# A change to a kernel

A Trainium2 kernel in raw Bass. Each change is traced through the code before it is run; then its result is given, and at the end why.

## The inputs

From the reference program:

~~~python
D_MODEL = 1024
BATCH = 1
SEQ = 1024
DEPTH = 2
GRID_W = 64
CTX_LEN = 256
HEAD_DIM = 64
EPS = 1e-6
NEG_INF = -1e30
A_HEADS = 8
A_KV_HEADS = 2
A_GROUP = A_HEADS // A_KV_HEADS
A_WINDOW = 128
A_BLOCK = 128
A_WIDTH = A_HEADS * HEAD_DIM
A_KV_WIDTH = A_KV_HEADS * HEAD_DIM
ROPE_BASE = 10000.0
B_GROUPS = 4
B_WIDTH = B_GROUPS * HEAD_DIM
CONV_W = 3
R_HEADS = 4
R_WIDTH = R_HEADS * HEAD_DIM
R_CHUNK = 128
F_GROUPS = 4
F_WIDTH = F_GROUPS * HEAD_DIM
N_BRANCH = 4
IN_NAMES = ("a_q", "a_k", "a_v", "a_z", "b_u", "b_b", "b_c", "b_z", "r_q", "r_k", "r_v", "r_z", "f_u", "f_z", "merge")
IN_SIZES = (A_WIDTH, A_KV_WIDTH, A_KV_WIDTH, A_WIDTH, B_WIDTH, B_WIDTH, B_WIDTH, B_WIDTH,
            R_WIDTH, R_WIDTH, R_WIDTH, R_WIDTH, F_WIDTH, F_WIDTH, N_BRANCH * D_MODEL)
IN_WIDTH = sum(IN_SIZES)
CTX_KV_NAMES = ("a_k", "a_v", "r_k", "r_v")
kernel_name = "hybrid_gated_branch_diffusion_trunk"
_drawn_inputs = setup_inputs
def setup_inputs(seed: int = 0) -> dict:
    key = jax.random.key(seed)
    ks = jax.random.split(key, 18)
    f32 = jnp.float32
    def nrm(k, shape, scale):
        return jax.random.normal(k, shape, f32) * scale
    decay_base = jnp.log(2.0 ** (5.0 + jnp.arange(R_HEADS, dtype=f32)) - 1.0)
    return {
        "x": nrm(ks[0], (BATCH, SEQ, D_MODEL), 1.0),
        "c": nrm(ks[1], (BATCH, D_MODEL), 1.0),
        "ctx": nrm(ks[2], (BATCH, CTX_LEN, D_MODEL), 1.0),
        "c_ctx": nrm(ks[3], (D_MODEL,), 1.0),
        "w_ada": nrm(ks[4], (DEPTH, D_MODEL, 3 * D_MODEL), 0.5 * D_MODEL ** -0.5),
        "b_ada": nrm(ks[5], (DEPTH, 3 * D_MODEL), 0.02),
        "norm_pre": 1.0 + nrm(ks[6], (DEPTH, D_MODEL), 0.05),
        "norm_post": 1.0 + nrm(ks[7], (DEPTH, D_MODEL), 0.05),
        "w_in": nrm(ks[8], (DEPTH, D_MODEL, IN_WIDTH), D_MODEL ** -0.5),
        "attn_sink": nrm(ks[9], (DEPTH, A_HEADS), 0.5),
        "conv_w": nrm(ks[10], (DEPTH, CONV_W, B_WIDTH), CONV_W ** -0.5),
        "conv_b": nrm(ks[11], (DEPTH, B_WIDTH), 0.02),
        "ret_decay": decay_base + nrm(ks[12], (DEPTH, 2, R_HEADS), 0.1),
        "w_o_attn": nrm(ks[13], (DEPTH, A_WIDTH, D_MODEL), A_WIDTH ** -0.5),
        "w_o_conv": nrm(ks[14], (DEPTH, B_WIDTH, D_MODEL), B_WIDTH ** -0.5),
        "w_o_ret": nrm(ks[15], (DEPTH, R_WIDTH, D_MODEL), R_WIDTH ** -0.5),
        "w_o_fourier": nrm(ks[16], (DEPTH, F_WIDTH, D_MODEL), F_WIDTH ** -0.5),
        "w_out": nrm(ks[17], (DEPTH, D_MODEL, D_MODEL), D_MODEL ** -0.5),
    }
def setup_inputs(seed=0):
    import zlib
    import numpy as np
    out = dict(_drawn_inputs(seed))
    spreads = {}
    factors = {'norm_post': 2.73, 'attn_sink': 8.0, 'conv_b': 8.0}
    for name, (base, spread) in spreads.items():
        noise = np.random.default_rng([zlib.crc32(name.encode()), seed]).standard_normal(out[name].shape)
        drawn = base * np.exp(spread * noise) if base else spread * noise
        out[name] = __import__('jax').numpy.asarray(drawn.astype(out[name].dtype))
    for name, factor in factors.items():
        out[name] = (out[name] * factor).astype(out[name].dtype)
    return out
~~~

## The kernel

This version passes the check below. Parts that the changes do not touch are left out, as marked.

~~~python
from contextlib import ExitStack
import concourse.bass as bass
from concourse import mybir
import numpy as np
F32 = mybir.dt.float32
F32R = mybir.dt.float32r
BF16 = mybir.dt.bfloat16
ALU = mybir.AluOpType
ACT = mybir.ActivationFunctionType
AX = mybir.AxisListType
P = 128
D = 1024
KT = D // P
SEQ = 1024
CTX = 256
DEPTH = 2
GRID_W = 64
HD = 64
# ... lines 19 to 28 left out
A_Q, A_K, A_V, A_Z, B_U, B_B, B_C, B_Z, R_Q, R_K, R_V, R_Z, F_U, F_Z, MERGE = (
    0, 4, 5, 6, 10, 12, 14, 16, 18, 20, 22, 24, 26, 28, 30)
Z_A, Z_B, Z_R, Z_F, ZT = 0, 4, 6, 8, 10
FILL = (R_Z, R_Z + 1, F_Z, F_Z + 1)
# ... lines 33 to 35 left out
        self.layer, self.ctx, self.full = layer, ctx, full
# ... lines 37 to 40 left out
        self.NT = self.T // P
# ... lines 42 to 45 left out
class Count:
    def __init__(self, eng):
        self.eng, self.n, self.i, self.per = eng, {}, None, {}
    def now(self, name, more=0):
        v = self.n.get(name, 0) + more
        if self.i is not None and self.per.get(name):
            return self.i * self.per[name] + v
        return v
    def take(self, name, by=1):
        self.n[name] = self.n.get(name, 0) + by
        return self.now(name)
    def up(self, name, by=1):
        self.n[name] = self.n.get(name, 0) + by
        return by
    def skip(self, name, by):
        self.n[name] = self.n.get(name, 0) + by
    def loop(self, times, body, **per):
        before = dict(self.n)
# ... lines 64 to 108 left out
def trunk(nc, a, out):
    with ExitStack() as ctx:
        def at(name, shape, offset, dt=F32):
            words = int(np.prod(shape[1:])) * (1 if dt != BF16 else 0.5)
            assert SBUF_START + 4 * (offset + words) <= 229368, name
            return nc.alloc_sbuf_tensor_at(name, shape, dt, offset=SBUF_START + 4 * offset)
# ... lines 115 to 121 left out
        W = RAW + 6144
        C = W + 18440
# ... lines 124 to 130 left out
        ident = const("ident", [P, P])
# ... lines 132 to 151 left out
        soft = const("softmax_stats", [P, 4, 4])
# ... lines 153 to 155 left out
        turned = at("rope_turned", [P, SEQ], W + 12288)
# ... lines 157 to 178 left out
        q_last = [at(f"a_q_split_last{n}", [P, 512], place, F32R) for n, place in enumerate(
            (Z + 3584, Z + 4096, Z + 4608, Z + 9728))]
        rope_a = at("rope_a", [P, 2, SEQ], W + 13312)
        kx = at("a_kT", [P, 2, 2, SEQ], W + 4096, F32R)
        vx = at("a_v", [P, 8, 2, 2, HD], W + 8192, F32R)
        prob = at("a_prob", [P, 4, 642], W + 10240)
# ... lines 185 to 190 stand in the diff
        c_u = at("b_u", [P, 2, SEQ], W)
        c_b = at("b_b", [P, 2, SEQ], W + 2048)
        c_cu = at("b_cu", [P, 2, SEQ + 4], W + 4096)
        c_y = at("b_y", [P, 2, SEQ], W + 6400)
# ... lines 195 to 205 left out
        rk_late = at("r_kT_late", [P, 2, CTX], Z + 5120)
# ... lines 207 to 229 left out
        ps = ctx.enter_context(nc.psum_tensor("ps", [P, 8, 512], F32))
        x_mid = nc.dram_tensor("x_mid", (SEQ, D), F32, kind="Internal").ap()
        c_mid = nc.dram_tensor("c_mid", (CTX, D), F32, kind="Internal").ap()
        gate_rows = nc.dram_tensor("gate_rows", (DEPTH, 2, D), F32, kind="Internal").ap()
        names = (
            "act_own", "dve_own",
            "w_high", "w_split", "w_slot", "w_used",
            "const_in", "c_in", "small_in", "gate_out", "x_out", "rope_in", "ret_in", "head_in", "post_in",
            "silu_c", "mod_rows", "mod_saved", "mod_cols", "gate_made", "log_exp", "log_one", "log_ln",
# ... lines 239 to 245 stand in the diff
            "folded", "four", "four_hi", "four_done",
            "gate", "opart_free", "y_hi", "y_split", "tot_done",
            "ada_row", "ada_turned", "ada_col", "gate_cols", "gate_turned", "gate_saved",
            "y_gate", "y_out", "row_in", "out_mean", "out_root", "x_new",
        )
        sem = {n: ctx.enter_context(nc.semaphore(n)) for n in names}
# ... lines 252 to 261 left out
        def pe_goes_on(eng, tally):
            eng.drain().then_inc(ended["pe"], tally.up("ended_pe"))
            tally.skip("ended_act", 1)
            tally.skip("ended_dve", 1)
# ... lines 266 to 294 left out
                return rk_late, rv_late, r_prev_late, r_inc_late, r_kz_late
            return rk, rv, r_prev, r_inc, r_kz
        def new_tokens(p, b):
# ... lines 298 to 311 stand in the diff
            return y_post[:, :, :], x_post[:, :, :]
        def token_tile(p, t):
            if p.late:
# ... lines 315 to 318 left out
        def z_tile(p, tile, count=1):
            return z_pass[p.s][:, 0:p.NB, tile:tile + count, :]
        def fill_bank(p, t):
            return 6 - 2 * (tile_no[p.n, t] % 2)
        def attention_steps(p):
            return [(qb, 2 * pair + hh) for pair in range(HEADS // 2) for qb in range(p.NT) for hh in range(2)]
# ... lines 325 to 329 left out
        def query(h, qb):
            if h < 6:
                return (q_first[:, h, :] if h < 4 else q_next[:, h - 4, :])[:, qb * P:(qb + 1) * P]
# ... lines 333 to 336 left out
        def _(eng):
            tally = Count(eng)
            unit = [0]
            def load(source, shape=None):
                src = source() if callable(source) else source
# ... lines 342 to 347 left out
                if tally.i is not None:
                    eng.sem_inc(sem["w_slot"], 1)
                eng.dma_start(dst, src).then_inc(landed[r], tally.up(f"w_landed{r}", 16))
# ... lines 351 to 414 left out
        def _(eng):
            tally = Count(eng)
            eng.sem_inc(sem["w_split"], tally.up("w_split", RING))
            def low(r):
                eng.wait_ge(sem["w_high"], tally.take("w_high"))
                eng.tensor_tensor(w_lo[:, r, :], raw[:, r, :], w_hi[:, r, :].bitcast(F32),
                                  ALU.subtract).then_inc(sem["w_split"], tally.up("w_split"))
            unit = [0]
            def low_parts(last):
                while unit[0] % RING and unit[0] < last:
                    low(unit[0] % RING)
                    unit[0] += 1
                rounds = (last - unit[0]) // RING
                def body(i):
                    for r in range(RING):
                        low(r)
                if rounds:
                    tally.loop(rounds, body, w_high=RING, w_split=RING)
                    unit[0] += RING * rounds
                while unit[0] < last:
# ... lines 435 to 456 stand in the diff
                    if i == 2:
                        low_parts(first + 2 * R_Z + 6 + LOOK)
                    eng.wait_ge(sem["ret_y"], tally.take("ret_y"))
                    eng.tensor_tensor(r_qx[:, i % 2, :, :], qd[:, :, n * P:(n + 1) * P], xi[:, :, :],
                                      ALU.mult).then_inc(sem["ret_qx"], tally.up("ret_qx"))
            def norm(p):
                if p.late:
                    tally.skip("hT_high", 2 * KT)
                    return
                for b in range(1 if p.kept else 0, p.NB):
                    for k in range(0, KT, 2):
                        eng.wait_ge(sem["hT_high"], tally.take("hT_high"))
                        c = slice(b * p.BW, (b + 1) * p.BW)
                        eng.tensor_tensor(hT[1][:, k, c], n_tmp[:, k % 4, 0:p.BW], hT[0][:, k, c].bitcast(F32),
                                          ALU.subtract).then_inc(sem["hT_low"], tally.up("hT_low"))
                        tally.skip("hT_high", 1)
            first = 0
            for p in passes:
                low_parts(first + LOOK)
# ... lines 476 to 485 left out
        def _(eng):
            tally = Count(eng)
            eng.sem_inc(sem["w_used"], tally.up("w_used", RING))
            eng.sem_inc(sem["ret_y"], tally.up("ret_y", 2))
            tally.skip("w_split", RING)
            unit = [0]
            def mm(dst, lhsT, rhs, start, stop):
                return eng.matmul(dst, lhsT, rhs, start=start, stop=stop)
# ... lines 494 to 513 left out
            def turn_tokens(p, b, k, bank):
# ... lines 515 to 520 left out
                last.then_inc(sem["turned"], tally.up("turned"))
# ... lines 522 to 571 left out
            def turn_values(p, t, before):
# ... lines 573 to 575 left out
                src = buf[raw_no[p.n, t] % 2]
# ... lines 577 to 580 left out
            def attention(p):
                steps = attention_steps(p)
                def window(qb):
                    if p.ctx:
                        return 0, 0
                    return max(qb - 1, 0), min(qb + 1, p.NT - 1) + 1
                def scores(n):
                    qb, h = steps[n]
                    kv, c = h // 4, 2 * (n % 2)
                    lo, hi = window(qb)
                    q = query(h, qb)
                    if n > 1:
                        eng.wait_ge(sem["prob"], tally.take("prob"))
                    if n // 2 % p.NT == 0:
                        eng.wait_ge(sem["sink_col"], tally.take("sink_col"))
                    if hi > lo:
                        L = (hi - lo) * P
                        mm(ps[:, c, 512 - L:512], q, kx[:, kv, 0, lo * P:hi * P], True, False)
                        mm(ps[:, c, 512 - L:512], q, kx[:, kv, 1, lo * P:hi * P], False, False)
                        if lo < qb < hi - 1:
                            mm(ps[:, c, 512 - L:512].rearrange("p (a n) -> p a n", n=P)[:, 0:3:2, :], ident_r[:, :],
                               mask_r[:, :, :], False, True)
                        elif lo < qb:
                            mm(ps[:, c, 512 - L:512 - L + P], ident_r[:, :], mask_r[:, 0, :], False, True)
                        else:
# ... lines 606 to 652 stand in the diff
                    for j in range(2):
                        last = eng.transpose(ps[:, 4 + i, j * P:(j + 1) * P], rk_late[:, j, n * P:(n + 1) * P], ident[:, :])
                    last.then_inc(sem["k_turned"], tally.up("k_turned"))
            def late_states(p):
                for i, n in enumerate(outside_in(p)):
                    eng.wait_ge(sem["kz"], tally.take("kz"))
                    eng.wait_ge(sem["inc_saved"], tally.take("inc_saved"))
                    for h in range(RH):
                        v = rv_late[:, n, h // 2, h % 2 * HD:h % 2 * HD + HD]
                        last = mm(ps[:, 6 + i, h * HD:(h + 1) * HD], r_kz_late[:, i, h, :, :], v, True, True)
                    last.then_inc(sem["inc"], tally.up("inc"))
            def states(p, fill=None):
                order = outside_in(p)
                def turn_keys(i):
                    for j in range(2):
                        last = eng.transpose(ps[:, i % 2, j * P:(j + 1) * P],
                                             rk[:, j, order[i] * P:(order[i] + 1) * P], ident[:, :])
                    last.then_inc(sem["k_turned"], tally.up("k_turned"))
                turn_keys(0)
                for i, n in enumerate(order):
# ... lines 673 to 683 left out
            def retention(p, fill):
                order = outside_in(p)[::-1]
                def scores(i):
                    c = slice(order[i] * P, (order[i] + 1) * P)
                    for h in range(RH):
                        rows = slice(h % 2 * HD, h % 2 * HD + HD)
                        last = mm(ps[:, h % 2, h // 2 * P:(h // 2 + 1) * P], rk[rows, h // 2, c],
                                  qd[rows, h, c], True, True)
                    last.then_inc(sem["sT"], tally.up("sT"))
# ... lines 693 to 857 left out
                eng.wait_ge(sem["prob"], tally.take("prob", 2))
# ... lines 859 to 882 left out
        def _(eng):
# ... lines 884 to 892 left out
            def act(dst, src, func=ACT.Copy, **kw):
                return eng.activation(dst, src, func, **kw)
# ... lines 895 to 905 left out
                eng.dma_start(ident[:, :], a["ident"]).then_inc(sem["const_in"], tally.up("const_in", 16))
# ... lines 907 to 942 left out
            def tokens(p, b):
                src = (a["ctx"][0] if p.ctx else a["x"][0]) if p.layer == 0 else (c_mid if p.ctx else x_mid)
                for t in range(b * p.TB, (b + 1) * p.TB):
                    eng.dma_start(token_tile(p, t), src[t * P:(t + 1) * P, :]).then_inc(x_in[t], tally.up(f"x_in{t}", 16))
# ... lines 947 to 961 left out
            def high(p, b, k):
# ... lines 963 to 973 left out
            def evacuate(p, t, dst, func=ACT.Copy, **kw):
# ... lines 975 to 983 left out
                first = 6 + tile_no[p.n, t] % 2 if p.late else fill_bank(p, t) if t in FILL else 2 * (tile_no[p.n, t] % 2)
                act(dst, banks(first, p), func, **kw).then_inc(sem["proj_out"], tally.up("proj_out"))
            def queries_high(p, t):
                src = buf[raw_no[p.n, A_Q + t] % 2]
# ... lines 988 to 998 left out
            def values_high(p):
                eng.wait_ge(sem["v_turned"], turned_no[p.n, A_V] + 1)
                for b in range(p.NB):
                    eng.activation(vx[:, 4 * b:4 * b + 4, :, 0, :], ps[:, 4 + b, :].rearrange(
                        "p (t k d) -> p t k d", k=2, d=HD), ACT.Copy).then_inc(sem["v_high"], tally.up("v_high"))
# ... lines 1004 to 1016 left out
            def attention(p):
                steps = attention_steps(p)
                def width(qb):
                    return 0 if p.ctx else (3 - (qb == 0) - (qb == p.NT - 1)) * P
                def sink_column(n):
                    h = steps[n][1]
                    act(ps[:, 2 * (n % 2) + 1, CTX:CTX + 1], sink[:, h:h + 1]).then_inc(
                        sem["sink_col"], tally.up("sink_col"))
                def exps(n):
                    qb, h = steps[n]
                    L, c, k = width(qb), 2 * (n % 2), n % 4
                    eng.wait_ge(sem["max"], tally.take("max"))
                    s_view = ps[:, c:c + 2, :].rearrange("p a n -> p (a n)")[:, 512 - L:513 + CTX]
                    eng.activation(prob[:, n % 4, 0:L + CTX + 1], s_view, ACT.Exp, bias=soft[:, k, 0:1], scale=1.0,
                                   accum_out=soft[:, k, 1:2]).then_inc(sem["prob"], tally.up("prob"))
# ... lines 1032 to 1044 stand in the diff
                        eng.wait_ge(sem["out_sum"], tally.now("out_sum"))
                    tally.skip("out_sum", 1)
                    eng.activation(o_low[:, :, :].rearrange("p h n -> p (h n)"), ps[HD:P, 7, :],
                                   ACT.Copy).then_inc(sem["out_low"], tally.up("out_low"))
                eng.activation(kc[:, :, 0, :], kd_c[:, :, :], ACT.Copy).then_inc(sem["act_own"], tally.up("act_own"))
                eng.activation(vc[:, :, :, 0, :], v_c[:, :, :].rearrange("p t (k d) -> p t k d", k=2),
# ... lines 1051 to 1066 stand in the diff
                    act(xi[:, h, :], r_tab[:, 4, :], ACT.Exp, scale=lgd[:, h:h + 1]).then_inc(sem["act_own"], tally.up("act_own"))
                for h in range(RH):
                    act(r_e[:, h, 0, :], r_tab[:, 0, :], ACT.Exp, scale=lg[:, h:h + 1]).then_inc(sem["act_own"], tally.up("act_own"))
                    act(r_e[:, h, 1, :], r_tab[:, 2, :], ACT.Exp, scale=lg[:, RH + h:RH + h + 1]).then_inc(sem["ret_exp"], tally.up("ret_exp"))
            def states(p):
                if p.full:
                    tile_range(p, FILL[0], FILL[0] + 1)
                into, first = ret_store(p)[3], 6 if p.late else 2
                for i, n in enumerate(outside_in(p)):
                    eng.wait_ge(sem["inc"], tally.take("inc"))
                    act(into[:, n, :, :], ps[:, first + i % 2, 0:RH * HD].rearrange("p (h d) -> p h d", h=RH)).then_inc(sem["inc_saved"], tally.up("inc_saved"))
                    if p.full and i == p.NT // 2 - 1:
# ... lines 1079 to 1081 left out
            def retention(p):
                order = outside_in(p)[::-1]
                eng.dma_start(f_bd[:, :], a["dft_head"][p.s].rearrange("p c n -> p (c n)")).then_inc(sem["head_in"], tally.up("head_in", 16))
                def squares(i):
                    eng.wait_ge(sem["ret_mean"], tally.take("ret_mean"))
                    for h in range(RH):
                        if tally.now("ret_square"):
                            eng.wait_ge(sem["ret_square"], tally.now("ret_square"))
                        act(r_sq[:, :], r_y[:, order[i], h, :], ACT.Square,
                            accum_out=r_stat[:, 3, order[i] * RH + h:order[i] * RH + h + 1]).then_inc(
# ... lines 1092 to 1105 left out
                act(r_stat[:, 2, 0:p.NT * RH], r_stat[:, 1, 0:p.NT * RH], ACT.Sqrt).then_inc(sem["ret_root"], tally.up("ret_root"))
# ... lines 1107 to 1113 left out
            def gated_high(p, b):
                for tile, count in BRANCH:
                    src = z_pass[p.s][:, b, tile:tile + count, :]
                    act(yT[1][0][:, tile:tile + count, 0:p.BW], src).then_inc(sem["y_hi"], tally.up("y_hi"))
            def sources(p, b):
                src = (a["ctx"][0] if p.ctx else a["x"][0]) if p.layer == 0 else (c_mid if p.ctx else x_mid)
# ... lines 1120 to 1276 left out
                stage_end(eng, tally, "act")
        @block.vector
        def _(eng):
# ... lines 1280 to 1286 stand in the diff
            tally.skip("w_used__done", RING)
            tally.skip("gate", 2)
            tally.skip("inc_saved", 2)
            tally.skip("ret_y_saved", 2)
            def tt(dst, x, y, op=ALU.mult):
                return eng.tensor_tensor(dst, x, y, op)
            def constants():
                eng.wait_ge(sem["const_in"], tally.take("const_in", 48))
                eng.tensor_copy(ident_r[:, :], ident[:, :]).then_inc(sem["dve_own"], tally.up("dve_own"))
                eng.tensor_copy(mask_r[:, :, :], m_mask[:, :, :]).then_inc(sem["dve_own"], tally.up("dve_own"))
                eng.wait_ge(sem["dve_own"], tally.now("dve_own"))
            def log_gamma(step):
# ... lines 1299 to 1301 left out
                eng.tensor_scalar(lt[:, 1, :], decay[:, :], -1.0, None, ALU.mult).then_inc(sem["dve_own"], tally.up("dve_own"))
                eng.wait_ge(sem["dve_own"], tally.now("dve_own"))
                tt(lt[:, 0, :], decay[:, :], lt[:, 1, :], ALU.max).then_inc(sem["log_one"], tally.up("log_one"))
            def log_gamma_next(step):
                if step == 3:
                    eng.wait_ge(sem["zeta_exp"], tally.take("zeta_exp"))
                    eng.tensor_scalar(zeta[:, :, :], zeta[:, :, :], SCALE, None, ALU.mult).then_inc(sem["dve_own"], tally.up("dve_own"))
# ... lines 1309 to 1317 left out
                tt(lt[:, 4, :], lt[:, 1, :], lt[:, 4, :], ALU.subtract).then_inc(sem["dve_own"], tally.up("dve_own"))
                eng.wait_ge(sem["dve_own"], tally.now("dve_own"))
                eng.reciprocal(lt[:, 5, :], lt[:, 2, :]).then_inc(sem["dve_own"], tally.up("dve_own"))
# ... lines 1321 to 1323 left out
            def log_gamma_last():
# ... lines 1325 to 1329 left out
                tt(lg[:, :], lt[:, 5, :], lt[:, 4, :], ALU.subtract).then_inc(sem["dve_own"], tally.up("dve_own"))
# ... lines 1331 to 1334 left out
            def next_modulation():
# ... lines 1336 to 1345 left out
                for s in range(2):
                    eng.tensor_copy(mod[:, s, 1, :], n_sum[:, s, 0:KT]).then_inc(sem["dve_own"], tally.up("dve_own"))
                    eng.scalar_tensor_tensor(mod[:, s, 0, :], n_sum[:, s, KT:2 * KT], 1.0, gpre[:, :],
                                                  ALU.add, ALU.mult).then_inc(sem["dve_own"], tally.up("dve_own"))
            def modulation(p):
# ... lines 1351 to 1354 left out
                for s in range(2):
                    tt(s4[:, :, 2 + s], sT[:, s, :], s4[:, :, s].bitcast(F32), ALU.subtract).then_inc(sem["dve_own"], tally.up("dve_own"))
# ... lines 1357 to 1368 left out
                for s in range(2):
                    eng.tensor_copy(mod[:, s, 1, :], cols[:, 0:KT, s]).then_inc(sem["dve_own"], tally.up("dve_own"))
                    eng.scalar_tensor_tensor(mod[:, s, 0, :], cols[:, KT:2 * KT, s], 1.0, gpre[:, :],
                                                  ALU.add, ALU.mult).then_inc(sem["dve_own"], tally.up("dve_own"))
                eng.wait_ge(sem["dve_own"], tally.now("dve_own"))
            def mean(p, b):
                at_ = slice(b * p.TB, (b + 1) * p.TB)
                eng.wait_ge(sem["square"], tally.take("square", p.TB))
                eng.tensor_scalar(n_stat[:, 1, at_], n_stat[:, 0, at_], 1.0 / D, EPS, ALU.mult, ALU.add).then_inc(sem["mean"], tally.up("mean"))
            def one_over_root(p, b):
                at_ = slice(b * p.TB, (b + 1) * p.TB)
                eng.wait_ge(sem["root"], tally.take("root"))
                eng.reciprocal(n_stat[:, 0, at_], n_stat[:, 2, at_]).then_inc(sem["dve_own"], tally.up("dve_own"))
                eng.wait_ge(sem["dve_own"], tally.now("dve_own"))
            def scale_tile(p, t):
                eng.tensor_scalar(token_tile(p, t), token_tile(p, t), n_stat[:, 0, t:t + 1], None, ALU.mult).then_inc(sem["normed"], tally.up("normed"))
# ... lines 1385 to 1392 left out
                eng.wait_ge(sem["turned"], tally.take("turned"))
# ... lines 1394 to 1403 left out
            def norm(p):
                for b in range(1 if p.kept else 0, p.NB):
                    c = slice(b * p.BW, (b + 1) * p.BW)
                    def low(k):
                        eng.wait_ge(sem["hT_high"], tally.take("hT_high", 2))
                        tt(hT[1][:, k, c], n_tmp[:, k % 4, 0:p.BW], hT[0][:, k, c].bitcast(F32), ALU.subtract).then_inc(sem["hT_low_odd"], tally.up("hT_low_odd"))
                    for k in range(KT):
                        eng.wait_ge(sem["turned"], tally.take("turned"))
# ... lines 1412 to 1415 left out
                        eng.tensor_scalar(n_tmp[:, k % 4, 0:p.BW], ps[:, k % 4, 0:p.BW], mod[:, p.s, 0, k:k + 1],
                                               mod[:, p.s, 1, k:k + 1], ALU.mult, ALU.add).then_inc(sem["hT_pre"], tally.up("hT_pre"))
# ... lines 1418 to 1425 left out
            def to(p, t, outs, last=True):
                src = buf[raw_no[p.n, t] % 2]
                placed(p, t)
                if not p.ctx:
                    eng.wait_ge(sem["raw_free"], tally.now("raw_free"))
                    eng.stream_shuffle(turned[:, 0:p.T], src[:, 0:p.T], [(i + 16) % 32 for i in range(32)]).then_inc(sem["dve_own"], tally.up("dve_own"))
                    eng.wait_ge(sem["dve_own"], tally.now("dve_own"))
                    table = rope_a if t <= A_K else rope
                    tt(src[:, 0:p.T], src[:, 0:p.T], table[:, 0, :]).then_inc(sem["dve_own"], tally.up("dve_own"))
                    tt(turned[:, 0:p.T], turned[:, 0:p.T], table[:, 1, :]).then_inc(sem["dve_own"], tally.up("dve_own"))
# ... lines 1436 to 1440 left out
            def split_queries(p, t):
                src = buf[raw_no[p.n, A_Q + t] % 2]
                if not p.ctx:
                    to(p, A_Q + t, [], False)
                    tt(src[:, :], src[:, :], turned[:, :], ALU.add).then_inc(sem["q_sum"], tally.up("q_sum"))
# ... lines 1446 to 1461 left out
            def a_keys(p):
# ... lines 1463 to 1466 left out
                key = buf[raw_no[p.n, A_K] % 2]
                to(p, A_K, [(key[:, :], 0, P)], False)
                eng.wait_ge(sem["dve_own"], tally.now("dve_own"))
                for which in range(2):
                    outs = halves(kx[:, 0, which, :], kx[:, 1, which, :])
                    for n, (dst, row, rows) in enumerate(outs):
                        src = key[row:row + rows, :]
                        if which == 0:
                            ins = eng.tensor_copy(dst, src)
                        else:
                            high = kx[row:row + rows, row // HD, 0, :]
# ... lines 1478 to 1481 left out
                for b in range(p.NB):
                    eng.wait_ge(sem["v_high"], tally.take("v_high"))
                    at_ = slice(4 * b, 4 * b + 4)
                    name = "raw_free" if b == p.NB - 1 else "dve_own"
                    tt(vx[:, at_, :, 1, :], ps[:, 4 + b, :].rearrange("p (t k d) -> p t k d", k=2, d=HD),
                       vx[:, at_, :, 0, :].bitcast(F32), ALU.subtract).then_inc(sem[name], tally.up(name))
            def r_keys(p):
# ... lines 1489 to 1492 left out
                for j in range(2):
                    save_values(p, R_V + j, ret_store(p)[1][:, 0:p.NT, j, :])
            def attention(p):
                steps = attention_steps(p)
                def width(qb):
                    return 0 if p.ctx else (3 - (qb == 0) - (qb == p.NT - 1)) * P
                def maximum(n):
                    c = 2 * (n % 2)
                    eng.wait_ge(sem["score"], tally.take("score"))
                    view = ps[:, c:c + 2, :].rearrange("p a n -> p (a n)")[
# ... lines 1503 to 1519 stand in the diff
                        eng.wait_ge(sem["gated"], tally.now("gated", g - 1))
                    for half in range(2):
                        rows = slice(half * HD, half * HD + HD)
                        ins = tt(o_sum[rows, g % 2, :, :], ps[0:HD, 7, :].rearrange("p (h n) -> p h n", h=4)[:, half::2, :],
                                 o_low[:, half::2, :], ALU.add)
                        ins.then_inc(sem["out_sum"], tally.up("out_sum")) if half else ins.then_inc(
                            sem["dve_own"], tally.up("dve_own"))
                eng.wait_ge(sem["a_split_high"], tally.take("a_split_high"))
                tt(kc[:, :, 1, :], kd_c[:, :, :], kc[:, :, 0, :].bitcast(F32), ALU.subtract).then_inc(
# ... lines 1529 to 1548 stand in the diff
                for j in range(2):
                    src = buf[raw_no[p.n, B_C + j] % 2]
                    placed(p, B_C + j)
                    eng.memset(c_cu[:, j, 1:2], 0.0).then_inc(sem["dve_own"], tally.up("dve_own"))
                    eng.memset(c_cu[:, j, 2 + p.T:3 + p.T], 0.0).then_inc(sem["dve_own"], tally.up("dve_own"))
                    tt(c_cu[:, j, 2:2 + p.T], src[:, 0:p.T], c_u[:, j, 0:p.T]).then_inc(sem["raw_free"], tally.up("raw_free"))
# ... lines 1555 to 1557 left out
                    eng.tensor_scalar(y, u[:, 1:1 + p.T], convw[:, j, 0:1], convw[:, j, 3:4], ALU.mult, ALU.add).then_inc(sem["dve_own"], tally.up("dve_own"))
                    eng.wait_ge(sem["dve_own"], tally.now("dve_own"))
                    eng.scalar_tensor_tensor(y, u[:, 2:2 + p.T], convw[:, j, 1:2], y, ALU.mult, ALU.add).then_inc(sem["dve_own"], tally.up("dve_own"))
                    eng.wait_ge(sem["dve_own"], tally.now("dve_own"))
                    eng.scalar_tensor_tensor(y, u[:, 3:3 + p.T], convw[:, j, 2:3], y, ALU.mult, ALU.add).then_inc(sem["dve_own"], tally.up("dve_own"))
# ... lines 1563 to 1565 left out
                for j in range(2):
                    placed(p, B_Z + j)
                    zz = z_tile(p, Z_B + j)[:, :, 0, :]
                    tt(zz, zz, c_y[:, j, 0:p.T].rearrange("p (b n) -> p b n", b=p.NB)).then_inc(sem["dve_own"], tally.up("dve_own"))
# ... lines 1570 to 1576 left out
            def scan(p, d, s):
                rows = slice(d * HD, (d + 1) * HD)
                r_prev, r_inc = ret_store(p)[2:4]
                order = list(range(p.NT))[::-1] if d else list(range(p.NT))
                new = r_prev[rows, order[s + 1], :, :] if s + 1 < p.NT else state_c[rows, :, :]
                for h in range(RH):
                    eng.scalar_tensor_tensor(new[:, h, :], r_prev[rows, order[s], h, :], gch[rows, h:h + 1],
                                             r_inc[rows, order[s], h, :], ALU.mult, ALU.add).then_inc(
# ... lines 1585 to 1611 left out
            def retention(p):
                order = outside_in(p)[::-1]
                def center(i):
# ... lines 1615 to 1617 left out
                    eng.tensor_scalar(r_stat[:, 0, m], r_stat[:, 0, m], 1.0 / HD, None, ALU.mult).then_inc(sem["dve_own"], tally.up("dve_own"))
                    eng.wait_ge(sem["dve_own"], tally.now("dve_own"))
                    tt(r_y[:, n, :, :], r_y[:, n, :, :], r_stat[:, 0, m].unsqueeze(2).to_broadcast([P, RH, HD]),
                       ALU.subtract).then_inc(sem["ret_mean"], tally.up("ret_mean"))
# ... lines 1622 to 1638 left out
                eng.tensor_scalar(r_stat[:, 1, 0:m], r_stat[:, 3, 0:m], 1.0 / HD, EPS, ALU.mult, ALU.add).then_inc(sem["ret_var"], tally.up("ret_var"))
                eng.wait_ge(sem["ret_root"], tally.take("ret_root"))
                eng.reciprocal(r_stat[:, 0, 0:m], r_stat[:, 2, 0:m]).then_inc(sem["dve_own"], tally.up("dve_own"))
                eng.wait_ge(sem["dve_own"], tally.now("dve_own"))
                eng.wait_ge(sem["ret_mean"], tally.now("ret_mean"))
                for b in range(p.NB):
                    g, c = slice(b * p.TB * RH, (b + 1) * p.TB * RH), slice(b * p.TB, (b + 1) * p.TB)
                    y = r_y[:, c, :, :].rearrange("p c h d -> p (c h) d")
                    tt(y, y, r_stat[:, 0, g].unsqueeze(2).to_broadcast([P, p.TB * RH, HD])).then_inc(sem["ret_norm"], tally.up("ret_norm"))
                def fold(j):
                    if not p.ctx:
                        placed(p, F_U + j)
                        first, second = f_u[:, j, 0:512], f_u[:, j, 512:1024]
# ... lines 1652 to 1655 left out
                for b in range(p.NB):
                    for j in range(2):
                        eng.wait_ge(sem["ret_yT"], tally.take("ret_yT"))
                        zz = z_pass[p.s][:, b, Z_R + j, :]
                        tt(zz, ps[:, 4 + 2 * j + b, 0:p.BW], zz).then_inc(sem["ret_done"], tally.up("ret_done"))
                fold(1)
            def fourier(p):
# ... lines 1663 to 1668 left out
                for part in range(1 if p.ctx else 2):
                    for j in range(2):
                        places = z_tile(p, Z_F + j)[:, :, 0, :]
                        if not p.ctx:
                            places = places[:, :, part::2]
# ... lines 1674 to 1839 left out
~~~

## The check

Each version is built for the chip and then run in the instruction-level simulator with its race detector on. The run must end, and the outputs must be finite and agree with the reference within bounds. A version can fail by a data race, a semaphore race, a deadlock, NaN or inf, wrong values, a read of memory that it has not written, or a refusal by the build. The simulator fills memory that was never written with NaN and refuses most reads of bytes that still belong to an earlier tile. The race detector takes semaphore waits and drains, with what follows from them, as order. Queue order serves between TensorE's matmuls and transposes, except in the row-tile case below; on another engine it does not order a compute instruction's write after an earlier compute instruction's read, whatever the distance. It also counts as data races, when nothing orders them, two engines on one PSUM bank and 32-partition quadrant, reads included; two matmuls from different row tiles of one tiling mode into one bank and quadrant; and two Pool instructions in which different Q7 cores both read or both write the same 16 partitions, the cores being counted from each operand's start partition. A wait on an engine's compute instruction covers its earlier compute instructions. Most reads of SBUF or PSUM bytes last written under another tensor's name are refused, padding included.

## Change 1, to the kernel above

~~~diff
--- before.py
+++ after.py
@@ -185,6 +185,8 @@
         pT_hi = at("a_probT_hi", [P, 5, 4, P], W + 12808, F32R)
         o_low = at("a_out_low", [HD, 4, P], W + 17416)
         o_sum = at("a_out_sum", [P, 2, 2, P], W + 17928)
+        over = [at("a_one_over_rows", [P, 4, P], C + 512), at("a_one_over_rows_ctx", [P, 4, P], W + 4096)]
+        over_cols = [at("a_one_over", [P, 2, P], C + 1024), at("a_one_over_ctx", [P, 2, P], W + 4608)]
         kc = at("a_kT_ctx", [P, 2, 2, CTX], Z + 2048, F32R)
         vc = at("a_v_ctx", [P, 2, 2, 2, HD], Z + 3072, F32R)
         pT_lo = at("a_probT_lo", [P, 5, 4, P], Z + 7168, F32R)
@@ -239,7 +241,8 @@
             "log_gamma", "zeta_exp",
             "square", "mean", "root", "normed", "turned", "hT_pre", "hT_high", "hT_low", "hT_low_odd",
             "proj_out", "raw_free", "v_turned",
-            "score", "sink_col", "max", "prob", "one_over", "prob_scaled", "probT", "probT_high", "probT_saved", "pv",
+            "score", "sink_col", "max", "prob", "one_over", "over_turned", "over_saved", "weighed", "pv",
+            "pT_turned0", "pT_turned1", "pT_turned2", "pT_high0", "pT_high1", "pT_high2", "pT_low0", "pT_low1", "pT_low2",
             "a_split_high", "a_split", "v_high", "q_sum", "q_high", "out_low", "out_sum", "gated",
             "ret_exp", "ret_qx", "k_turned", "kz", "inc", "inc_saved", "sT", "sc", "ret_y", "ret_y_saved",
             "ret_mean", "ret_square", "ret_var", "ret_root", "ret_norm", "ret_yT", "ret_done",
@@ -298,14 +301,14 @@
             return x_keep[:, :, :].rearrange("p t (h n) -> p (t h) n", h=2) if feeds_next(p, b) else results(p, b)[1]
         def outside_in(p):
             return [c for k in range(p.NT // 2) for c in (k, p.NT - 1 - k)]
-        def turned_at(n, count):
-            first = 5 * 512 + 512 - P if n % 2 and count == 5 else (6 if n % 2 else 4) * 512
-            return [((first + j * P) // 512, (first + j * P) % 512) for j in range(count)]
-        def turned_view(n, count):
-            first = turned_at(n, count)[0]
-            start = (first[0] - 4) * 512 + first[1]
-            return ps[:, 4:7, :].rearrange("p a n -> p (a n)")[:, start:start + count * P].rearrange(
-                "p (j n) -> p j n", n=P)
+        def key_blocks(p, qb):
+            return 2 if p.ctx else 5 - (qb == 0) - (qb == p.NT - 1)
+        def chunk(p, qb, c):
+            return max(min(key_blocks(p, qb) - 2 * c, 2), 0)
+        def heads_of(g):
+            return slice(2 * (g % 2), 2 * (g % 2) + 2)
+        def turned_chunk(c, blocks):
+            return ps[:, 4 + c, 0:blocks * 2 * P].rearrange("p (j h n) -> p j h n", h=2, n=P)
         def results(p, b):
             if b < p.NB - 1:
                 return y_first[:, :, 0:512], x_post_first[:, :, 0:512]
@@ -435,22 +438,15 @@
                     low(unit[0] % RING)
                     unit[0] += 1
             def attention(p):
-                groups = p.NT * 2
-                def gated(g):
+                for g in range(p.NT * 2):
                     pair, qb = g // (p.NT // 2), 2 * (g % (p.NT // 2))
-                    eng.wait_ge(sem["out_sum"], tally.take("out_sum"))
                     zz = z_pass[p.s][:, qb // p.TB, Z_A + pair, (qb % p.TB) * P:(qb % p.TB + 2) * P].rearrange(
                         "p (a n) -> p a n", n=P)
+                    eng.wait_ge(sem["over_saved"], tally.take("over_saved", 2))
+                    eng.tensor_tensor(zz, over[p.s][:, heads_of(g), :], zz, ALU.mult).then_inc(sem["weighed"], tally.up("weighed"))
+                    eng.wait_ge(sem["weighed"], tally.now("weighed"))
+                    eng.wait_ge(sem["out_sum"], tally.take("out_sum"))
                     eng.tensor_tensor(zz, o_sum[:, g % 2, :, :], zz, ALU.mult).then_inc(sem["gated"], tally.up("gated"))
-                for n, (qb, h) in enumerate(attention_steps(p)):
-                    w = CTX + (0 if p.ctx else (3 - (qb == 0) - (qb == p.NT - 1)) * P)
-                    eng.wait_ge(sem["one_over"], tally.take("one_over"))
-                    x = prob[:, n % 4, 0:w]
-                    eng.tensor_tensor(x, x, soft[:, n % 4, 2:3].to_broadcast([P, w]),
-                                      ALU.mult).then_inc(sem["prob_scaled"], tally.up("prob_scaled"))
-                    if n > 4 and n % 4 == 3:
-                        gated(n // 4 - 1)
-                gated(groups - 1)
             def retention(p):
                 eng.wait_ge(ended["dve"], p.stage + 5)
                 for i, n in enumerate(outside_in(p)[::-1]):
@@ -606,47 +602,62 @@
                             mm(ps[:, c, 512 - P:512], ident_r[:, :], mask_r[:, 1, :], False, True)
                     mm(ps[:, c + 1, 0:CTX], q, kc[:, kv, 0, :], True, False)
                     mm(ps[:, c + 1, 0:CTX], q, kc[:, kv, 1, :], False, True).then_inc(sem["score"], tally.up("score"))
-                def turn(n):
-                    qb, h = steps[n]
+                pairs, probs = len(steps) // 2, tally.now("prob")
+                def turn_over(g):
+                    eng.wait_ge(sem["one_over"], tally.take("one_over"))
+                    if tally.now("over_turned"):
+                        eng.wait_ge(sem["over_saved"], tally.now("over_turned"))
+                    if tally.now("pT_turned2"):
+                        eng.wait_ge(sem["pT_low2"], tally.now("pT_turned2"))
+                    eng.transpose(ps[:, 6, 2 * P:3 * P], over_cols[p.s][:, g % 2, :], ident[:, :]).then_inc(
+                        sem["over_turned"], tally.up("over_turned"))
+                def turn(g, c):
+                    blocks = chunk(p, steps[2 * g][0], c)
+                    if not blocks:
+                        return
+                    eng.wait_ge(sem["prob"], probs + 2 * g + 2)
+                    if tally.now(f"pT_turned{c}"):
+                        eng.wait_ge(sem[f"pT_low{c}"], tally.now(f"pT_turned{c}"))
+                    dst = turned_chunk(c, blocks)
+                    for j in range(blocks):
+                        for hh in range(2):
+                            w = slice((2 * c + j) * P, (2 * c + j + 1) * P)
+                            last = eng.transpose(dst[:, j, hh, :], prob[:, 2 * (g % 2) + hh, w], ident[:, :])
+                    last.then_inc(sem[f"pT_turned{c}"], tally.up(f"pT_turned{c}"))
+                def values(g, c):
+                    qb, h = steps[2 * g]
                     lo, hi = window(qb)
-                    places = turned_at(n, hi - lo + 2)
-                    eng.wait_ge(sem["prob_scaled"], tally.take("prob_scaled"))
-                    eng.wait_ge(sem["probT_saved"], tally.take("probT_saved"))
-                    order = sorted(range(len(places)), key=lambda j: places[j][0] == 5)
-                    for j in order:
-                        bank, col = places[j]
-                        if bank == 5:
-                            eng.wait_ge(sem["probT_saved"], tally.now("probT_saved", 1))
-                        last = eng.transpose(ps[:, bank, col:col + P], prob[:, n % 4, j * P:(j + 1) * P], ident[:, :])
-                    last.then_inc(sem["probT"], tally.up("probT"))
-                def values(n):
-                    qb, h = steps[n]
-                    lo, hi = window(qb)
-                    kv, count, pair = h // 4, hi - lo + 2, n // 2 % 2
-                    if pair == 0:
+                    kv, count = h // 4, hi - lo + 2
+                    if not chunk(p, qb, c):
+                        return
+                    if c == 0 and g % 2 == 0:
                         if tally.now("out_sum"):
                             eng.wait_ge(sem["out_sum"], tally.now("out_sum"))
                         tally.skip("out_sum", 1)
-                    dst, heads = ps[:, 7, pair * 2 * P:(pair + 1) * 2 * P], slice(2 * pair, 2 * pair + 2)
-                    for j in range(count):
+                    eng.wait_ge(sem[f"pT_low{c}"], tally.take(f"pT_low{c}"))
+                    dst = ps[:, 7, g % 2 * 2 * P:(g % 2 + 1) * 2 * P]
+                    for j in range(2 * c, 2 * c + chunk(p, qb, c)):
                         v = vx[:, lo + j, kv, :, :] if j < hi - lo else vc[:, j - (hi - lo), kv, :, :]
-                        mm(dst, v, pT_hi[:, j, heads, :], j == 0, False)
-                        last = mm(dst, v, pT_lo[:, j, heads, :], False, j == count - 1)
-                    if pair:
+                        mm(dst, v, pT_hi[:, j, heads_of(g), :], j == 0, False)
+                        last = mm(dst, v, pT_lo[:, j, heads_of(g), :], False, j == count - 1)
+                    if g % 2 and 2 * c + chunk(p, qb, c) == count:
                         last.then_inc(sem["pv"], tally.up("pv"))
                 eng.wait_ge(sem["a_split"], tally.take("a_split"))
-                scores(0)
-                scores(1)
-                for n in range(len(steps) + 1):
-                    if n + 2 < len(steps):
-                        scores(n + 2)
-                    if n:
-                        turn(n - 1)
-                    if n > 1 and n % 2 == 1:
-                        eng.wait_ge(sem["probT_saved"], tally.now("probT_saved", 1))
-                        values(n - 2)
-                eng.wait_ge(sem["probT_saved"], tally.now("probT_saved", 2))
-                values(len(steps) - 1)
+                for g in range(pairs + 3):
+                    if g < pairs:
+                        scores(2 * g)
+                    if g > 2:
+                        values(g - 3, 0)
+                        values(g - 3, 1)
+                    if g < pairs:
+                        scores(2 * g + 1)
+                    if g > 2:
+                        values(g - 3, 2)
+                    if 0 < g <= pairs:
+                        turn_over(g - 1)
+                        turn(g - 1, 2)
+                        turn(g - 1, 0)
+                        turn(g - 1, 1)
             def late_keys(p):
                 eng.wait_ge(sem["raw_free"], 2 + raw_no[p.n, R_V + 1] + 1)
                 for i, n in enumerate(outside_in(p)):
@@ -1032,13 +1043,18 @@
                     if n + 2 < len(steps) and (n + 2) // 2 % p.NT == 0:
                         eng.wait_ge(sem["prob"], tally.now("prob"))
                         sink_column(n + 2)
-                def save(n):
-                    qb, h = steps[n]
-                    count = (width(qb) + CTX) // P
-                    eng.wait_ge(sem["probT"], tally.take("probT"))
-                    src = turned_view(n, count)
-                    eng.activation(pT_hi[:, 0:count, n % 4, :], src, ACT.Copy).then_inc(
-                        sem["probT_high"], tally.up("probT_high"))
+                weighed = tally.now("weighed")
+                def save(g, c):
+                    blocks = chunk(p, steps[2 * g][0], c)
+                    if blocks:
+                        eng.wait_ge(sem[f"pT_turned{c}"], tally.take(f"pT_turned{c}"))
+                        eng.activation(pT_hi[:, 2 * c:2 * c + blocks, heads_of(g), :], turned_chunk(c, blocks), ACT.Copy).then_inc(
+                            sem[f"pT_high{c}"], tally.up(f"pT_high{c}"))
+                def save_over(g):
+                    eng.wait_ge(sem["over_turned"], tally.take("over_turned"))
+                    if g > 3:
+                        eng.wait_ge(sem["weighed"], weighed + g // 2 - 1)
+                    act(over[p.s][:, g % 4, :], ps[:, 6, 2 * P:3 * P]).then_inc(sem["over_saved"], tally.up("over_saved"))
                 def low_half():
                     eng.wait_ge(sem["pv"], tally.take("pv"))
                     if tally.now("out_sum"):
@@ -1051,16 +1067,21 @@
                                ACT.Copy).then_inc(sem["a_split_high"], tally.up("a_split_high"))
                 sink_column(0)
                 sink_column(1)
-                exps(0)
-                for n in range(len(steps)):
-                    if n + 1 < len(steps):
-                        exps(n + 1)
-                    if n:
-                        save(n - 1)
-                    if n > 4 and n % 4 == 1:
+                pairs = len(steps) // 2
+                for g in range(pairs + 3):
+                    if g < pairs:
+                        exps(2 * g)
+                    if g > 2 and g % 2 == 0:
                         low_half()
-                save(len(steps) - 1)
-                low_half()
+                    if 0 < g <= pairs:
+                        save(g - 1, 2)
+                    if g < pairs:
+                        exps(2 * g + 1)
+                    if 0 < g <= pairs:
+                        save(g - 1, 0)
+                        save_over(g - 1)
+                        save(g - 1, 1)
+                tally.skip("weighed", pairs // 2)
             def decay_tables():
                 eng.wait_ge(sem["ret_in"], tally.now("ret_in"))
                 for h in range(RH):
@@ -1280,7 +1301,6 @@
             tally = Count(eng)
             eng.sem_inc(sem["hT_pre"], tally.up("hT_pre", 4))
             eng.sem_inc(sem["raw_free"], tally.up("raw_free", 2))
-            eng.sem_inc(sem["probT_saved"], tally.up("probT_saved", 2))
             eng.sem_inc(sem["four_done"], tally.up("four_done", 2))
             eng.sem_inc(sem["opart_free"], tally.up("opart_free", 2))
             eng.sem_inc(sem["ada_col"], tally.up("ada_col"))
@@ -1503,17 +1523,20 @@
                         :, 512 - width(steps[n][0]):513 + CTX]
                     eng.tensor_reduce(soft[:, n % 4, 0:1], view, AX.X, ALU.max, negate=True).then_inc(
                         sem["max"], tally.up("max"))
-                def one_over(n):
-                    k = n % 4
-                    eng.wait_ge(sem["prob"], tally.take("prob"))
-                    eng.reciprocal(soft[:, k, 2:3], soft[:, k, 1:2]).then_inc(sem["one_over"], tally.up("one_over"))
-                def low(n):
-                    qb, h = steps[n]
-                    count = (width(qb) + CTX) // P
-                    eng.wait_ge(sem["probT_high"], tally.take("probT_high"))
-                    src = turned_view(n, count)
-                    tt(pT_lo[:, 0:count, n % 4, :], src, pT_hi[:, 0:count, n % 4, :].bitcast(F32),
-                       ALU.subtract).then_inc(sem["probT_saved"], tally.up("probT_saved"))
+                turned = tally.now("over_turned")
+                def one_over(g):
+                    eng.wait_ge(sem["prob"], tally.take("prob", 2))
+                    if g > 1:
+                        eng.wait_ge(sem["over_turned"], turned + g - 1)
+                    eng.reciprocal(over_cols[p.s][:, g % 2, :].rearrange("p (h d) -> p h d", d=HD),
+                                   soft[:, heads_of(g), 1:2].to_broadcast([P, 2, HD])).then_inc(sem["one_over"], tally.up("one_over"))
+                def low(g, c):
+                    blocks = chunk(p, steps[2 * g][0], c)
+                    if blocks:
+                        eng.wait_ge(sem[f"pT_high{c}"], tally.take(f"pT_high{c}"))
+                        high = pT_hi[:, 2 * c:2 * c + blocks, heads_of(g), :].bitcast(F32)
+                        tt(pT_lo[:, 2 * c:2 * c + blocks, heads_of(g), :], turned_chunk(c, blocks), high, ALU.subtract).then_inc(
+                            sem[f"pT_low{c}"], tally.up(f"pT_low{c}"))
                 def add_halves(g):
                     eng.wait_ge(sem["out_low"], tally.take("out_low"))
                     if tally.now("gated") + g > 1:
@@ -1529,20 +1552,23 @@
                     sem["dve_own"], tally.up("dve_own"))
                 tt(vc[:, :, :, 1, :], v_c[:, :, :].rearrange("p t (k d) -> p t k d", k=2),
                    vc[:, :, :, 0, :].bitcast(F32), ALU.subtract).then_inc(sem["a_split"], tally.up("a_split"))
-                groups = len(steps) // 4
-                maximum(0)
-                maximum(1)
-                for n in range(len(steps)):
-                    one_over(n)
-                    if n > 1:
-                        low(n - 2)
-                    if n + 2 < len(steps):
-                        maximum(n + 2)
-                    if n > 4 and n % 4 == 2:
-                        add_halves(n // 4 - 1)
-                low(len(steps) - 2)
-                low(len(steps) - 1)
-                add_halves(groups - 1)
+                pairs, groups = len(steps) // 2, len(steps) // 4
+                for g in range(pairs + 3):
+                    if 1 < g <= pairs + 1:
+                        low(g - 2, 2)
+                    if g < pairs:
+                        maximum(2 * g)
+                    if 1 < g <= pairs + 1:
+                        low(g - 2, 0)
+                    if 0 < g <= pairs:
+                        one_over(g - 1)
+                    if 1 < g <= pairs + 1:
+                        low(g - 2, 1)
+                    if g < pairs:
+                        maximum(2 * g + 1)
+                    if g > 2 and g % 2 == 0:
+                        add_halves((g - 3) // 2)
+                tally.skip("over_turned", pairs)
                 tally.skip("gated", groups)
                 eng.wait_ge(sem["gated"], tally.now("gated"))
             def convolution(p):
~~~

### Trace

1. Hunks in order.
- Allocation: new `over` (C+512, ctx W+4096) and `over_cols` (C+1024, ctx W+4608).
- Semaphores: `prob_scaled`, `probT*` removed; `over_turned`, `over_saved`, `weighed`, `pT_turned/high/low0..2` added.
- Helpers: chunk c lives in PSUM bank 4+c, two heads per block.
- Pool: `prob` no longer scaled; `zz` is multiplied by `over`, then by `o_sum`.
- PE: `turn_over` writes bank 6 columns 256:384; `turn` and `values` work per chunk.
- ACT: `save`, `save_over`, new loop.
- DVE: initial `probT_saved` increment removed; `one_over`, `low`, new loop.

2. Shapes. NT=8 gives 64 steps and 32 pairs g with qb = g%8. Block counts are 4 at qb 0 and 7, else 5, so chunks are (2,2,0) or (2,2,1); ctx gives (2,0,0). Chunk 2 takes bank 6 columns 0:256, clear of 256:384. Chunks 0 and 1 fill 512 columns each. All writes to PSUM are fp32 transposes.

3. Does bank 6 see two engines at once?
- `turn_over(g-1)` waits `over_saved >= over_turned`, covering ACT `save_over(g-2)`, and `pT_low2 >= pT_turned2`, covering DVE `low(g-2,2)`. `turn(g-1,2)` follows those waits.
- ACT `save(g-1,2)` waits `pT_turned2`, which covers the earlier `turn_over`.
- Of the PE's semaphores, ACT `save_over(k)` waits only `over_turned` k+1. The PE write `turn(k,2)` is covered because ACT ran `save(k,2)` earlier in the same trip, waiting on `pT_turned2`. With no chunk 2 there is no such write.
- Next PE write of bank 6 is `turn_over(k+1)`, behind `over_saved`.

4. ACT `save_over(k)` against DVE `low(k,2)`, both reading bank 6 on all quadrants. `low(k,2)` is the first DVE instruction of trip g=k+2 and waits `pT_high2` from `save(k,2)`, issued in ACT trip k+1. That ACT trip runs: `exps(2k+2)`, `save(k,2)`, `exps(2k+3)`, `save(k,0)`, `save_over(k)`, `save(k,1)`. So `save_over(k)` comes after the instruction that DVE waits on, and `pT_high2` does not cover it.

5. Do earlier DVE waits cover `save_over(k)`? DVE trip k+1 waits `pT_high*` for pair k-1, `score` for 2k+2 and 2k+3, `prob` to 2k+2, `over_turned` for k-2, and `out_low`. PE `scores(2k+3)` stands in PE trip k+1 before `turn_over(k)`, so it cannot follow `save_over(k)`. `low_half` of ACT trip k+1 precedes `save(k,2)`. None of these puts `low(k,2)` after `save_over(k)`.

6. The other direction: is `save_over(k)` after `low(k,2)` completes? ACT waits before it, with k=1 (qb=1, chunk 2 has one block), trip 2:
- `exps(4)` waits `max` for `maximum(4)`, DVE trip 2.
- `save(1,2)` waits `pT_turned2`=1.
- `exps(5)` waits `maximum(5)`, the end of DVE trip 2; `low(1,2)` is in DVE trip 3.
- `save(1,0)` waits `pT_turned0`=2 from `turn(1,0)`, which waited `pT_low0` for `low(0,0)`, DVE trip 2.
- `save_over(1)` waits `over_turned`=2, behind `one_over(1)`, DVE trip 2; `weighed` is waited only for g > 3.

Nothing from DVE trip 3 is waited on. For larger k the `weighed` wait refers to group k//2-2, which is older still. So `act(over..., ps[:, 6, 2*P:3*P])` and `tt(pT_lo..., turned_chunk(2, blocks), ...)` are unordered reads of bank 6, partitions 0–127. The Trainium skill, "PSUM — Partial Sum Buffer", states that a ScalarE read and a VectorE read on one bank and quadrant collide even on disjoint columns, and the check counts this as a data race. It arises at k=1 of the first pass with `p.ctx` false. A ctx pass has no chunk 2 and is free of it.

7. Can a hang come earlier? First trips of the full pass:
- PE trip 1: `scores(2)` waits prob 1, `scores(3)` prob 2, `turn_over(0)` waits `one_over`=1, which DVE trip 1 gives after `maximum(2)` and prob 2. `turn(0,0)` and `turn(0,1)` need prob 2.
- ACT trip 1: `exps(2)`, `exps(3)` needs `maximum(3)`; DVE reaches it after `one_over(0)`. Saves follow.
- PE trip 2: `scores(4)`, `scores(5)`, `turn_over(1)` needs `one_over(1)`, DVE trip 2, after `low(0,0)`, whose `save(0,0)` is in ACT trip 1. `turn(1,0)` waits `pT_low0`=1, given.
- Trip 3: `values(0,0)` takes `pT_low0`=1.
- `low_half` in ACT trip 4 waits `pv`=1 from `values(1,2)` in PE trip 4, which follows `scores(9)` waiting prob 8, that is `exps(7)` of ACT trip 3. No cycle.
- `save_over(4)` waits `weighed` 1; Pool group 0 needs `over_saved` 2 only. `save_over(6)` needs `weighed` 2, behind `gated(0)` and `out_sum` 1 from `add_halves(0)` in DVE trip 4, given.

Last trips: g=34 runs `values(31,·)`, `low_half` and `add_halves(15)`; that makes 16 groups on every engine. Progress holds throughout.

8. `pT_hi` reuse: `save(k,c)` overwrites heads read by `values(k-2,c)`, issued in PE trip k+1 before `turn(k,c)`; the wait on `pT_turned{c}` covers those earlier PE instructions. `low(k,c)` follows `pT_high{c}`, so `pT_lo` is covered too.

9. `prob` and `soft` slots: `exps(2g)` overwrites the slot read by `turn(g-2,·)` in PE trip g-1; `max` follows `score` of `scores(2g)` in trip g, which is later. The sum read by `one_over(g-2)` in DVE trip g-1 is covered by the wait on `maximum(2g)`. `over_cols` slot reuse is closed by `over_turned >= turned + g - 1`.

10. Bank 7: group pair 1 starts with `first_mm` after `values(g-3,2)` of pair 0 finished in the previous trip, so no open group is cleared. Values: `over` row h·64+d holds 1/sum of head h at token column n, matching `o_sum` rows and `zz` blocks qb, qb+1 for pairs 2G, 2G+1.

11. Placement of `over` at C+512..C+1280 depends on the constant layout, which is left out. The ctx copies alias `kx`, unused when the window is empty. The reciprocal with a step-0 broadcast input reads SBUF fp32; the Trainium skill does not say more on that form.

12. Weighing. No deadlock appears, the counts agree across engines, and the other reuses close on quoted waits. The one open fault is the unordered pair `save_over(k)` on ScalarE and `low(k,2)` on VectorE in PSUM bank 6, present for every middle query block and first at k=1. The forecast is a data race reported as a PSUM bank conflict.

Verdict before the run: it fails with a data race (chance of passing: 6 in 100).

### Result

The version failed with a data race.

~~~text
PsumBankConflict: PSUM bank conflict (core 0): Activation READ(ps) and the earlier DVE READ(ps) both use PSUM bank 6, partitions 0-31, and nothing orders them: the earlier instruction is DVE instruction #345 and engine Activation is only synchronized with DVE instructions through #344.
Prior Instruction I-17749 : DVE TensorTensor wait:S[pT_high2]>=1 out=[dt.float32r@a_probT_lo_122_set+2304:[[2560, 128], [1, 256]]] in=[dt.float32@ps_set+3072:[[4096, 128], [1, 256]], dt.float32@a_probT_hi_113_set+2304:[[2560, 128], [1, 256]]] op=AluOpType.subtract  update:S[pT_low2]++1
Current Instruction I-13765 : ACT Activation wait:S[over_turned]>=10 out=[dt.float32@a_one_over_rows_116_set+128:[[512, 128], [1, 128]]] in=[dt.float32@ps_set+3328:[[4096, 128], [1, 128]], 0, 1, 0] func=ActivationFunctionType.Copy  update:S[over_saved]++1
~~~

## Trying a fix

Step 6 found it. DVE #345, `low(1,2)`, waits only `pT_high2` >= 1. Activation's `over_turned` >= 10 is eight ctx pairs plus `save_over(1)`, whose slot is +128. Both read bank 6. `low(g, 2)` needs `over_saved` too; `turned + g + 1` counts it.

~~~diff
--- before.py
+++ after.py
@@ -1535,4 +1535,6 @@
                     if blocks:
                         eng.wait_ge(sem[f"pT_high{c}"], tally.take(f"pT_high{c}"))
+                        if c == 2:
+                            eng.wait_ge(sem["over_saved"], turned + g + 1)
                         high = pT_hi[:, 2 * c:2 * c + blocks, heads_of(g), :].bitcast(F32)
                         tt(pT_lo[:, 2 * c:2 * c + blocks, heads_of(g), :], turned_chunk(c, blocks), high, ALU.subtract).then_inc(
~~~

The new wait puts `low(g, 2)` after `save_over(g)`; the next `save_over` already follows that low through `turn_over` and `pT_low2`. `save_over(g)` belongs to ACT trip g+1 and needs only DVE work through trip g+1, while the wait stands in trip g+2, so no cycle appears. Both semaphores rise once per pair, so the base fits. The main risk is a hidden fault, such as the placement at `C + 512` or bank 6 after attention, which rest on left-out lines. Chance of passing: 77 in 100.

The patched version passed the check.

The run confirms that `low(g, 2)` now follows `save_over(g)` and that the placement and bank 6 worries did not show; the patched version was not run on a chip. "eight ctx pairs plus `save_over(1)`" makes ten only because `save_over(0)` counts too; that a ctx pass came first rests on left-out lines. The patch cures the fault and gives up the overlap of those two reads. In attention, banks 4 and 5 are read only by `save` and by the `low` that waits on it, so they need no such wait.

## Why change 1 failed

The rule comes from the check and from the Trainium skill, "PSUM — Partial Sum Buffer": two engines on one bank and quadrant collide, reads included, even on disjoint columns.

Before the change, the turned probabilities were all that banks 4 to 6 held in attention. `low(n)` waited on `probT_high` from `save(n)`, and the next turn into the same bank waited on `probT_saved`, so no ACT read stood outside that chain. `save_over` adds one after the counted save.

A chip would be harmed whenever the two reads overlap: that page reports status 1004 and wrong data for colliding readers (not run on a chip).

The trace in hindsight. The verdict was right, and steps 4 to 6, which decided it, hold. One sentence is too wide: step 2's "All writes to PSUM are fp32 transposes" holds for the chunks and `turn_over`, but `scores` and `values` write PSUM with matmuls and `sink_column` writes it from ACT. Step 5's list leaves out the `gated` wait in `add_halves`, which reaches only older pairs, so its conclusion stands. Step 11 rested on left-out lines; the patched version keeps the placement of `over` and the broadcast reciprocal, so both doubts close for the simulator.

To carry over. When a change places a second result in spare columns of a PSUM bank, list every TensorE write and every ScalarE and VectorE read or write of that bank and quadrant, and check that each pair on different engines is ordered, reads against reads included; a wait on one instruction does not cover later ones on that engine.
